# Start-of-layer schedule: placement of the four small parameter loads on the scalar queue, and of weight piece 4 relative to the last four gain chunks

A Trainium2 kernel in raw Bass, reviewed for correctness before it was run.

## The reference

~~~python
import math
import jax, jax.numpy as jnp
from jax import lax
import numpy as np
D_MODEL = 2048
BATCH = 1
SEQ = 256
DEPTH = 2
CHUNK = 64
Q_BLOCK = 128
D_DIFF = D_MODEL // 2
DIFF_HEAD_DIM = 128
DIFF_QK_HALF = DIFF_HEAD_DIM // 2
N_DIFF_HEADS = D_DIFF // DIFF_HEAD_DIM
DIFF_SCALE = 1.0 / math.sqrt(DIFF_QK_HALF)
D_POOL = D_MODEL // 4
POOL_WINDOWS = (2, 4, 8, 16)
N_POOL_GROUPS = len(POOL_WINDOWS)
POOL_GROUP = D_POOL // N_POOL_GROUPS
CONV_CH = D_MODEL // 4
CONV_K = 31
D_IN = 3 * D_DIFF + D_POOL + 2 * CONV_CH
D_MIX = D_DIFF + D_POOL + CONV_CH
D_FF = ((8 * D_MODEL // 3 + 127) // 128) * 128
FFN_CONV_K = 3
RMS_EPS = 1e-6
LN_EPS = 1e-5
kernel_name = "hybrid_diffattn_pool_conformer_convffn"
def rmsnorm(x, g):
    xf = x.astype(jnp.float32)
    y = xf * lax.rsqrt(jnp.mean(xf * xf, axis=-1, keepdims=True) + RMS_EPS)
    return (y * g.astype(jnp.float32)).astype(x.dtype)
def layernorm(x, g, b):
    xf = x.astype(jnp.float32)
    mu = jnp.mean(xf, axis=-1, keepdims=True)
    var = jnp.mean(jnp.square(xf - mu), axis=-1, keepdims=True)
    y = (xf - mu) * lax.rsqrt(var + LN_EPS)
    return (y * g.astype(jnp.float32) + b.astype(jnp.float32)).astype(x.dtype)
def causal_dwconv(x, w, b):
    k = w.shape[0]
    y = lax.conv_general_dilated(
        x, w[:, None, :].astype(x.dtype), window_strides=(1,), padding=[(k - 1, 0)],
        dimension_numbers=("NWC", "WIO", "NWC"), feature_group_count=x.shape[-1])
    return y + b.astype(x.dtype)
def multiscale_pool(u, w_pool, pool_scale):
    bsz, s, _ = u.shape
    ug = u.reshape(bsz, s, N_POOL_GROUPS, POOL_GROUP)
    c = jnp.cumsum(ug.astype(jnp.float32), axis=1)
    t = jnp.arange(s)
    means = []
    for g, w in enumerate(POOL_WINDOWS):
        cg = c[:, :, g]
        lag = jnp.pad(cg, ((0, 0), (w, 0), (0, 0)))[:, :s]
        cnt = jnp.minimum(t + 1, w).astype(jnp.float32)[None, :, None]
        means.append((cg - lag) / cnt)
    pooled = jnp.stack(means, axis=2).astype(u.dtype) - ug
    y = jnp.einsum("bsgc,gcd->bsgd", pooled, w_pool)
    return y.reshape(bsz, s, D_POOL) * pool_scale
def diff_attention(q, k, v, lam, lam_init, head_gain):
    bsz, s, h, _ = q.shape
    nb = s // Q_BLOCK
    slopes = jnp.exp2(-8.0 * (jnp.arange(h, dtype=jnp.float32) + 1.0) / h)
    kpos = jnp.arange(s)
    k1, k2 = k[..., :DIFF_QK_HALF], k[..., DIFF_QK_HALF:]
    qb = q.reshape(bsz, nb, Q_BLOCK, h, 2 * DIFF_QK_HALF).transpose(1, 0, 2, 3, 4)
    def block(args):
        qblk, i = args
        tpos = i * Q_BLOCK + jnp.arange(Q_BLOCK)
        allowed = (kpos // CHUNK)[None, :] <= (tpos // CHUNK)[:, None]
        dist = jnp.abs(tpos[:, None] - kpos[None, :]).astype(jnp.float32)
        bias = jnp.where(allowed[None], -slopes[:, None, None] * dist[None], -jnp.inf)
        def probs(qh, kh):
            sc = jnp.einsum("bqhd,bkhd->bhqk", qh, kh).astype(jnp.float32) * DIFF_SCALE + bias
            return jax.nn.softmax(sc, axis=-1)
        a = probs(qblk[..., :DIFF_QK_HALF], k1) - lam * probs(qblk[..., DIFF_QK_HALF:], k2)
        return jnp.einsum("bhqk,bkhd->bqhd", a.astype(v.dtype), v)
    o = lax.map(block, (qb, jnp.arange(nb)))
    o = o.transpose(1, 0, 2, 3, 4).reshape(bsz, s, h, DIFF_HEAD_DIM)
    of = o.astype(jnp.float32)
    of = of * lax.rsqrt(jnp.mean(of * of, axis=-1, keepdims=True) + RMS_EPS)
    of = of * head_gain.astype(jnp.float32) * (1.0 - lam_init)
    return of.astype(v.dtype).reshape(bsz, s, h * DIFF_HEAD_DIM)
def conformer_conv(c_in, dw_w, dw_b, ln_g, ln_b, pw_w, pw_b):
    a = c_in[..., :CONV_CH] * jax.nn.sigmoid(c_in[..., CONV_CH:])
    a = causal_dwconv(a, dw_w, dw_b)
    a = jax.nn.silu(layernorm(a, ln_g, ln_b))
    return a @ pw_w + pw_b
def setup_inputs(seed: int = 0) -> dict:
    key = jax.random.key(seed)
    ks = jax.random.split(key, 24)
    f32 = jnp.float32
    nrm = lambda k, shape, scale: jax.random.normal(k, shape, f32) * scale
    L = DEPTH
    return {
        "x": jax.random.normal(ks[0], (BATCH, SEQ, D_MODEL), f32),
        "norm_mix": 1.0 + nrm(ks[1], (L, D_MODEL), 0.05),
        "w_in": nrm(ks[2], (L, D_MODEL, D_IN), D_MODEL ** -0.5),
        "lam_q1": nrm(ks[3], (L, DIFF_QK_HALF), 0.1),
        "lam_k1": nrm(ks[4], (L, DIFF_QK_HALF), 0.1),
        "lam_q2": nrm(ks[5], (L, DIFF_QK_HALF), 0.1),
        "lam_k2": nrm(ks[6], (L, DIFF_QK_HALF), 0.1),
        "diff_head_gain": 1.0 + nrm(ks[7], (L, N_DIFF_HEADS, DIFF_HEAD_DIM), 0.05),
        "pool_w": nrm(ks[8], (L, N_POOL_GROUPS, POOL_GROUP, POOL_GROUP), POOL_GROUP ** -0.5),
        "pool_scale": 1.0 + nrm(ks[9], (L, D_POOL), 0.1),
        "conv_dw_w": nrm(ks[10], (L, CONV_K, CONV_CH), CONV_K ** -0.5),
        "conv_dw_b": nrm(ks[11], (L, CONV_CH), 0.02),
        "conv_ln_g": 1.0 + nrm(ks[12], (L, CONV_CH), 0.05),
        "conv_ln_b": nrm(ks[13], (L, CONV_CH), 0.02),
        "conv_pw_w": nrm(ks[14], (L, CONV_CH, CONV_CH), CONV_CH ** -0.5),
        "conv_pw_b": nrm(ks[15], (L, CONV_CH), 0.02),
        "w_out": nrm(ks[16], (L, D_MIX, D_MODEL), D_MIX ** -0.5),
        "norm_ffn": 1.0 + nrm(ks[17], (L, D_MODEL), 0.05),
        "w_ffn_in": nrm(ks[18], (L, D_MODEL, 2 * D_FF), D_MODEL ** -0.5),
        "ffn_conv_w": nrm(ks[19], (L, FFN_CONV_K, D_FF), FFN_CONV_K ** -0.5),
        "ffn_conv_b": nrm(ks[20], (L, D_FF), 0.02),
        "w_ffn_out": nrm(ks[21], (L, D_FF, D_MODEL), D_FF ** -0.5),
        "final_norm": 1.0 + nrm(ks[22], (D_MODEL,), 0.05),
    }
def reference(x, norm_mix, w_in, lam_q1, lam_k1, lam_q2, lam_k2, diff_head_gain,
              pool_w, pool_scale, conv_dw_w, conv_dw_b, conv_ln_g, conv_ln_b,
              conv_pw_w, conv_pw_b, w_out, norm_ffn, w_ffn_in, ffn_conv_w,
              ffn_conv_b, w_ffn_out, final_norm):
    bsz, s, _ = x.shape
    o_k = D_DIFF
    o_v = 2 * D_DIFF
    o_a = 3 * D_DIFF
    o_c = 3 * D_DIFF + D_POOL
    for l in range(DEPTH):
        h = rmsnorm(x, norm_mix[l])
        p = h @ w_in[l]
        q = p[..., :o_k].reshape(bsz, s, N_DIFF_HEADS, DIFF_HEAD_DIM)
        k = p[..., o_k:o_v].reshape(bsz, s, N_DIFF_HEADS, DIFF_HEAD_DIM)
        v = p[..., o_v:o_a].reshape(bsz, s, N_DIFF_HEADS, DIFF_HEAD_DIM)
        a_in = p[..., o_a:o_c]
        c_in = p[..., o_c:]
        lam_init = 0.8 - 0.6 * math.exp(-0.3 * l)
        lam = (jnp.exp(jnp.sum(lam_q1[l].astype(jnp.float32) * lam_k1[l].astype(jnp.float32)))
               - jnp.exp(jnp.sum(lam_q2[l].astype(jnp.float32) * lam_k2[l].astype(jnp.float32)))
               + lam_init)
        y_b = diff_attention(q, k, v, lam, lam_init, diff_head_gain[l])
        y_a = multiscale_pool(a_in, pool_w[l], pool_scale[l])
        y_c = conformer_conv(c_in, conv_dw_w[l], conv_dw_b[l], conv_ln_g[l],
                             conv_ln_b[l], conv_pw_w[l], conv_pw_b[l])
        x = x + jnp.concatenate([y_b, y_a, y_c], axis=-1) @ w_out[l]
        h = rmsnorm(x, norm_ffn[l])
        gu = h @ w_ffn_in[l]
        g = causal_dwconv(gu[..., :D_FF], ffn_conv_w[l], ffn_conv_b[l])
        x = x + (jax.nn.silu(g) * gu[..., D_FF:]) @ w_ffn_out[l]
    return rmsnorm(x, final_norm)
_drawn_inputs = setup_inputs
def setup_inputs(seed=0):
    import zlib
    import numpy as np
    out = dict(_drawn_inputs(seed))
    spreads = {}
    factors = {'conv_dw_b': 3.396, 'conv_ln_b': 7.193, 'conv_pw_b': 4.502, 'ffn_conv_b': 4.652}
    for name, (base, spread) in spreads.items():
        noise = np.random.default_rng([zlib.crc32(name.encode()), seed]).standard_normal(out[name].shape)
        drawn = base * np.exp(spread * noise) if base else spread * noise
        out[name] = __import__('jax').numpy.asarray(drawn.astype(out[name].dtype))
    for name, factor in factors.items():
        out[name] = (out[name] * factor).astype(out[name].dtype)
    return out
~~~

## The kernel before

This version passed the check below.

Parts that the change does not touch are left out, as marked.

~~~python
import math
LAYERS = 2
DM = 2048
S = 256
P = 128
KC = DM // P
NH = 8
HALF = 64
CHUNK = 64
FF = 5504
FC = FF // P
POOL_WINDOWS = (2, 4, 8, 16)
CONV_K = 31
PAD = CONV_K - 1
NT = 4
RING = 4
PB = 8
PIECE = PB * P
A_COLS = (3584, 4096, 2048, 0, 1024, 512, 1536, 2560, 3072)
CV, CG, V0, Q0, K0, Q1, K1, V1, PO = range(9)
A_TILES = (4, 4, 2, 4, 4, 4, 4, 2, 4)
A_BANKS = ((0, 1, 2, 3), (0, 1, 2, 3), (0, 1)) + ((2, 3, 0, 1),) * 4 + ((2, 3), (0, 1, 2, 3))
B_CHUNKS = (12, 13, 14, 15, 0, 1, 2, 3, 8, 9, 10, 11, 4, 5, 6, 7)
CJ = FC // NT
CR = FC - CJ * NT
DP = (FC + 1) // 2
A0 = 0
B0 = A0 + 9 * 8
C0 = B0 + 4 * 8
CT = C0 + CJ * 16
D0 = CT + 12
PIECES = D0 + 4 * DP
assert PIECES % RING == 0
TA = [sum(A_TILES[:g]) for g in range(9)]
TB = sum(A_TILES)
TC = TB + 16
TT = TC + CJ * 8
TD = TT + 2 * NT
TILES = TD + 16
CREDIT = 8
P_NF, P_NN, P_HG, P_PS, P_DW = 0, 16, 32, 40, 44
P_DB = P_DW + 4 * CONV_K
P_LG, P_LB, P_PB = P_DB + 4, P_DB + 8, P_DB + 12
P_FF = P_DB + 16
P_LI = P_FF + 4 * FC
NPAR = P_LI + 2
P_LAM = NPAR
K_ND, K_ID, K_ON, K_IC = 0, 256, 384, 512
NCON = K_IC + 4 * 16
SCORE_AT = (41, 44, 47, 50, 57, 60, 62, 65)
VALUES_AT = (47, 50, 53, 56, 64, 66, 68, 71)
LN_AT = 49
POOL_CHUNKS = 4
STORES = ((4, 2), (6, 2), (8, 2), (10, 2), (0, 4), (12, 2), (14, 2))
FIRST_X = 8
X_LOADS = {0: 0, 2: 1, 4: 2, 8: 3, 12: 4}
def group_ends():
    ends = [(g * 8 + 7, TA[g] + A_TILES[g] - 1) for g in range(9)]
    ends += [(B0 + 8 * g + 7, TB + 4 * g + 3) for g in range(4)]
    for j in range(CJ):
        ends += [(C0 + 16 * j + 7, TC + 8 * j + 3), (C0 + 16 * j + 15, TC + 8 * j + 7)]
    ends += [(CT + 5, TT + NT - 1), (CT + 11, TT + 2 * NT - 1)]
    ends += [(D0 + DP * g + DP - 1, TD + 4 * g + 3) for g in range(4)]
    return ends
ENDS = dict(group_ends())
SLOT_INCS = PIECES - len(ENDS)
def slot_count(idx):
    return idx + 1 - sum(1 for e in ENDS if e <= idx)
def lam_init(l):
    return 0.8 - 0.6 * math.exp(-0.3 * l)
STEPS = {"dve": 211, "loop": 5, "pool": 128}
SEEN = {}
def program(nc, xT, wstream, params, lamv, consts, poolw, pww, outT):
    import concourse.bass as bass
    from concourse import mybir
    from contextlib import ExitStack
    f32, f32r = mybir.dt.float32, mybir.dt.float32r
    ALU, ACT, AX = mybir.AluOpType, mybir.ActivationFunctionType, mybir.AxisListType
    ctx = ExitStack()
    with ctx:
        def sb(name, shape, dt=f32, where=ctx):
            return where.enter_context(nc.sbuf_tensor(name, shape, dt))
        def sem(name):
            return ctx.enter_context(nc.semaphore(name))
        x = sb("x", [P, KC, S])
        xg = sb("xg", [P, KC, 2 * S], f32r)
        raw = sb("raw", [P, RING, PIECE])
        whi = sb("whi", [P, RING, PIECE], f32r)
        wlo = sb("wlo", [P, RING, PIECE], f32r)
        con = sb("con", [P, NCON])
        par = sb("par", [P, NPAR + 1])
# ... lines 92 to 101 left out
        with ExitStack() as mixers:
            mix = sb("mix", [P, KC, 2 * S], f32r, mixers)
            qT = sb("qT", [P, NH, S], f32, mixers)
            kT = sb("kT", [P, NH, S], f32, mixers)
            v = sb("v", [P, 2, NH * P], f32, mixers)
            glu = sb("glu", [P, NT, PAD + S], f32, mixers)
            pw_sb = sb("pw_sb", [P, 4, 4 * P], f32, mixers)
            poolw_sb = sb("poolw_sb", [P, 4, P], f32, mixers)
            E = sb("E", [P, 2, 2, 3 * P], f32, mixers)
            att = sb("att", [P, 3 * P], f32, mixers)
# ... lines 112 to 122 left out
        ps = [ctx.enter_context(nc.psum_tensor(f"bank{b}", [P, 512], f32)) for b in range(8)]
        S0, S1, AT = ps[4], ps[5], ps[6]
        OUT = AT[:, 0:S]
        MISC = ps[7][:, 0:S]
        POOLED = [ps[4][:, 0:S], ps[5][:, 0:S], MISC, ps[6][:, 0:S]]
        HEADS = POOLED
        lam_all = E[:, 0].rearrange("p m k -> p (m k)")
        lam_in, lam_prod = lam_all[:, 0:256], lam_all[:, 256:384]
        negdist, ident, ones = con[:, K_ND:K_ND + S], con[:, K_ID:K_ID + P], con[:, K_ON:K_ON + P]
        raw_landed = [sem(f"raw_landed{s}") for s in range(RING)]
        hi_ready = sem("hi_ready")
        lo_ready = sem("lo_ready")
# ... lines 135 to 153 left out
        x_loaded = [sem(f"x_loaded{s}") for s in range(5)]
        pointwise_landed, poolw_landed = sem("pointwise_landed"), sem("poolw_landed")
        gate_scaled = sem("gate_scaled")
        gated = sem("gated")
# ... lines 158 to 207 left out
        HALVES = 28 + 2 * FC
        HC = 28
        DVE_STEPS, DVE_LOOP = STEPS["dve"], STEPS["loop"]
        POOL_STEPS = STEPS["pool"]
        FFG = CJ + 1
# ... lines 213 to 224 left out
        def _(sp):
            sp.dma_start(par[:, P_NN:P_NN + KC], params[LAYERS][:, 0:KC]).then_inc(gain_loaded, 16)
            first_loads = ((0, 2), (2, 2), (4, 4))
            for s, (c, n) in enumerate(first_loads):
# ... lines 229 to 235 left out
            for s, c in ((3, 8), (4, 12)):
                sp.dma_start(x[:, c:c + 4, :], xT[:, c:c + 4, :]).then_inc(x_loaded[s], 16)
            def load(r, s):
                sp.wait_ge(lo_ready, r * RING + (s - RING + 1))
                sp.dma_start(raw[:, s, :], wstream[bass.ds(r * RING + s, 1), :, :]
                             .rearrange("o p c -> p (o c)")).then_inc(raw_landed[s], 16)
            with sp.Fori(1, LAYERS * PIECES // RING) as r:
                for s in range(RING):
                    load(r, s)
            for s in range(2):
                load(LAYERS * PIECES // RING, s)
            for q, (c, n) in enumerate(STORES):
                if c:
# ... lines 249 to 255 left out
        def _(act):
# ... lines 257 to 261 left out
            act.wait_ge(gain_loaded, 16)
            nc.scalar.activation(credit[:, 0:1], par[:, P_NN:P_NN + 1], ACT.Copy)
            for c in range(FIRST_X):
                if c in X_LOADS:
                    act.wait_ge(x_loaded[X_LOADS[c]], 16)
                gain_hi(c, P_NN)
                if c in (1, 3):
                    s, first = c // 2, 0
# ... lines 270 to 276 left out
            with act.Fori(0, LAYERS) as l:
                def hi(idx, rel, count=None):
                    s = rel % RING
                    act.wait_ge(raw_landed[s], (l * (PIECES // RING) + (idx - s) // RING + 1) * 16
                                if isinstance(idx, int) else count[2])
                    if isinstance(idx, int):
                        old = idx - RING
                        if old < 0:
                            pass
# ... lines 286 to 288 left out
                            act.wait_ge(slot_free, l * SLOT_INCS + slot_count(old))
                    elif count[0] == "tile":
                        act.wait_ge(acc_done, count[1])
                    else:
                        act.wait_ge(slot_free, count[1])
                    nc.scalar.activation(whi[:, s, :], raw[:, s, :], ACT.Copy).then_inc(hi_ready, 1)
                def halves(tile, banks):
                    for i, b in enumerate(banks):
                        act.wait_ge(acc_done, l * TILES + tile + i + 1)
                        nc.scalar.activation(half[:, i, :], ps[b][:, S:2 * S], ACT.Copy).then_inc(half_ready, 1)
                def halves_a(g):
                    before = {CV: None, CG: TA[CG], Q0: None, K0: TA[K0], Q1: TA[Q1], K1: TA[K1], PO: TA[K1] + 4}[g]
                    if before:
                        act.wait_ge(evacuated, l * TILES + before + CREDIT)
                    if g == Q0:
                        act.wait_ge(glu_ready, l + 1)
                    halves(TA[g], A_BANKS[g])
                def residual_hi(g, tile, gains):
                    for i in range(NT):
                        c = 4 * g + i
                        act.wait_ge(evacuated, l * TILES + tile + i + 1 + CREDIT)
                        gain_hi(c, gains)
                def rms(n):
                    act.wait_ge(stat_done, l * 2 + n + 1)
                    w = S + 2 if n == 0 else S
                    nc.scalar.activation(rstd[:, 0:w], ps[4][:, 0:w], ACT.Sqrt, bias=eps[:, 0:1],
                                         scale=1.0 / DM).then_inc(rms_ready, 1)
                hooks = {}
                def at(idx, fn, *args):
                    hooks.setdefault(idx, []).append((fn, args))
                def run(a, b):
                    for idx in range(a, b):
                        hi(idx, idx)
                        for fn, args in hooks.get(idx, ()):
                            fn(*args)
                def small_loads():
                    act.wait_ge(evacuated, l * TILES + CREDIT)
                    act.wait_ge(xg_ready, l * 32 + KC)
                    act.dma_start(par[:, 0:NPAR], params[bass.ds(l, 1)].rearrange("o p n -> p (o n)")) \
                        .then_inc(params_loaded, 16)
                    act.dma_start(lam_in, lamv[bass.ds(l, 1)].partition_broadcast(P)).then_inc(lam_loaded, 16)
                    act.dma_start(pw_sb[:], pww[bass.ds(l, 1)].rearrange("o p c n -> p (o c) n")).then_inc(pointwise_landed, 16)
                    act.dma_start(poolw_sb[:], poolw[bass.ds(l, 1)].rearrange("o p c n -> p (o c) n")).then_inc(poolw_landed, 16)
                def lam_exps():
                    act.wait_ge(params_loaded, (l + 1) * 16)
                    act.wait_ge(lam_dots, l + 1)
                    nc.scalar.activation(sm[:, 0, 0:2], mx[:, 0, 0:2], ACT.Exp).then_inc(lam_exp, 1)
                def sigmoid():
                    act.wait_ge(gate_scaled, l + 1)
                    nc.scalar.activation(half[:], half[:], ACT.Sigmoid).then_inc(gated, 1)
                def ln_mean():
                    act.wait_ge(lnsum_done, l + 1)
                    nc.scalar.activation(y[:, 0, :], MISC, ACT.Copy, scale=1.0 / (4 * P)).then_inc(mean_ready, 1)
                def ln_square():
                    act.wait_ge(centred, l + 1)
                    nc.scalar.activation(y[:], gt[:, :, 0:S], ACT.Square).then_inc(squared, 1)
                def ln_std():
                    act.wait_ge(lnsq_done, l + 1)
                    nc.scalar.activation(y[:, 0, :], MISC, ACT.Sqrt, bias=eps[:, 1:2],
                                         scale=1.0 / (4 * P)).then_inc(lnstd_ready, 1)
                def swish():
                    act.wait_ge(normed, l + 1)
                    for i in range(4):
                        nc.scalar.activation(gt[:, i, 0:S], gt[:, i, 0:S], ACT.Silu, bias=par[:, P_LB + i:P_LB + i + 1],
                                             scale=par[:, P_LG + i:P_LG + i + 1]).then_inc(swish_ready, 1)
                def pw_hi(i):
                    act.wait_ge(pw_done, l * 4 + i + 1)
                    nc.scalar.activation(mix[:, 12 + i, 0:S], MISC, ACT.Identity,
                                         bias=par[:, P_PB + i:P_PB + i + 1]).then_inc(chi_ready, 1)
                def exps(h):
                    act.wait_ge(max_ready, l * NH + h + 1)
                    for b in range(2):
                        for m in range(2):
                            e = E[:, h % 2, m, b * P:P + 2 * P * b]
                            nc.scalar.activation(e, e, ACT.Exp, bias=nmx[:, h, 2 * b + m:2 * b + m + 1],
                                                 accum_out=sm[:, h, 2 * b + m:2 * b + m + 1]).then_inc(exp_ready, 1)
                def scale_first(h):
                    act.wait_ge(norms_ready, l * NH + h + 1)
# ... lines 367 to 384 left out
                    act.wait_ge(head_sq, l * 16 + 8 * q + 8)
                    nc.scalar.activation(hr[:, 4 * q:4 * q + 4, :], hs[:, 4 * q:4 * q + 4, :], ACT.Sqrt,
                                         bias=eps[:, 0:1], scale=1.0 / P).then_inc(head_rms, 1)
                def head_hi(h, region):
                    act.wait_ge(headT_done, l * NH + h + 1)
                    nc.scalar.activation(mix[:, h, 0:S], region, ACT.Copy,
                                         scale=par[:, P_HG + h:P_HG + h + 1]).then_inc(hhi_ready, 1)
                def pool_hi(*tiles):
                    for i in tiles:
                        act.wait_ge(pool_done, l * 4 + i + 1)
                        nc.scalar.activation(mix[:, 8 + i, 0:S], POOLED[i], ACT.Copy,
                                             scale=par[:, P_PS + i:P_PS + i + 1]).then_inc(phi_ready, 1)
                def gate_halves(j, tile, nt):
                    if isinstance(j, int) and j == 0:
                        act.wait_ge(evacuated, l * TILES + TC + CREDIT)
                    else:
                        act.wait_ge(hidden_ready, l * FFG + j)
                    halves(tile, range(nt))
                def gate_taps(j, nt):
                    act.wait_ge(gate_ready, l * FFG + j + 1)
                    for i in range(nt):
                        col = P_FF + (j * NT + i) * 4
                        nc.scalar.activation(y[:, i, :], gt[:, i, 2:S + 2], ACT.Identity,
                                             bias=par[:, bass.ds(col + 3, 1)],
                                             scale=par[:, bass.ds(col + 2, 1)]).then_inc(tap_ready, 1)
                def gate_silu(j, nt):
                    act.wait_ge(taps_done, l * FC + j * NT + nt)
                    nc.scalar.activation(y[:, 0:nt, :], y[:, 0:nt, :], ACT.Silu).then_inc(silu_ready, 1)
                def up_halves(j, tile, nt):
                    act.wait_ge(evacuated, l * TILES + tile + CREDIT)
                    halves(tile, [4 + i for i in range(nt)])
                def hidden_hi(j, nt):
                    act.wait_ge(hid_ready, l * FFG + j + 1)
                    nc.scalar.activation(hidden[:, bass.ds(j * NT, nt), 0:S], half[:, 0:nt, :],
                                         ACT.Copy).then_inc(hidhi_ready, 1)
                at(RING, small_loads)
                at(8, rms, 0)
                at(13, lam_exps)
                for i in range(4):
                    at(LN_AT + 14 + i, pw_hi, i)
                for h in range(NH):
                    n = SCORE_AT[h]
                    at(n + 4, exps, h)
                    at(n + 6, scale_first, h)
                    at(n + 8, copy_attT, h)
                    at(VALUES_AT[h] + 3, head_squares, h)
                at(63, heads_rms, 0)
                at(VALUES_AT[7] + 4, heads_rms, 1)
                at(18, sigmoid)
                at(LN_AT + 3, ln_mean)
                at(LN_AT + 5, ln_square)
                at(LN_AT + 9, ln_std)
                at(LN_AT + 11, swish)
                for h in range(4):
                    at(68 + 2 * h, head_hi, h, MISC)
                    at(79 + h // 2, head_hi, 4 + h, HEADS[h])
                at(77, pool_hi, 0, 1)
                at(78, pool_hi, 2, 3)
                for g in range(9):
                    if g not in (V0, V1):
                        at(8 * g + 9, halves_a, g)
                for g in range(4):
                    at(B0 + 8 * g + 10, residual_hi, g, TB + 4 * g, P_NF)
                at(C0 + 8, rms, 1)
                def pair_hooks(put, j, c, tile, ng, nt):
                    put(c + ng + 2, gate_halves, j, tile, nt)
                    put(c + ng + 3, gate_taps, j, nt)
                    put(c + ng + 5, gate_silu, j, nt)
                    put(c + 2 * ng + 2, up_halves, j, tile + NT, nt)
                    put(c + 2 * ng + 4, hidden_hi, j, nt)
                pair_hooks(at, 0, C0, TC, 8, NT)
                pair_hooks(at, CJ, CT, TT, 6, CR)
                for g in range(2):
                    at(D0 + DP * (g + 1) + 2, residual_hi, g, TD + 4 * g, P_NN)
                act.wait_ge(evacuated, l * TILES + CREDIT - 3)
                hi(2, 2)
                act.wait_ge(evacuated, l * TILES + CREDIT)
                hi(3, 3)
                act.wait_ge(x_loaded[X_LOADS[8]], 16)
                for c in range(FIRST_X, 12):
                    gain_hi(c, P_NN)
                act.wait_ge(x_loaded[X_LOADS[12]], 16)
                for i in range(NT):
                    act.wait_ge(evacuated, l * TILES + CREDIT - 3 + i)
                    square(i)
                for c in range(12, KC):
                    gain_hi(c, P_NN)
                run(4, C0 + 21)
                with act.Fori(1, CJ) as j:
                    own = {}
                    pair_hooks(lambda k, *f: own.setdefault(k, []).append(f), j, 0, j * 8 + TC, 8, NT)
                    for rel in range(5, 21):
                        old = C0 + rel - RING
                        count = (("tile", l * TILES + j * 8 + ENDS[old] + 1) if old in ENDS else
                                 ("slot", l * SLOT_INCS + j * 14 + slot_count(old)))
                        s = (C0 + rel) % RING
                        landed = (l * (PIECES // RING) + j * 4 + (C0 + rel - s) // RING + 1) * 16
                        hi(j, C0 + rel, count=count + (landed,))
                        for f in own.get(rel, ()):
                            f[0](*f[1:])
                run(CT + 5, PIECES + 2)
            nc.scalar.activation(credit[:, 0:1], eps[:, 0:1], ACT.Sqrt)
            for i in range(NT):
                act.wait_ge(evacuated, LAYERS * TILES + CREDIT - 3 + i)
                square(i)
            act.wait_ge(stat_done, 2 * LAYERS + 1)
            nc.scalar.activation(rstd[:, 0:S], ps[0][:, 0:S], ACT.Sqrt, bias=eps[:, 0:1],
                                 scale=1.0 / DM).then_inc(rms_ready, 1)
            act.wait_ge(ssq_part, LAYERS + 1)
            act.wait_ge(xg_ready, 32 * LAYERS + POOL_CHUNKS)
            for c in range(POOL_CHUNKS):
                nc.scalar.activation(x[:, c, :], x[:, c, :], ACT.Copy,
                                     scale=par[:, P_NN + c:P_NN + c + 1]).then_inc(prescaled, 1)
        @block.vector
        def _(dve):
            st = Steps(dve, dve_step)
            step, settle = st.step, st.settle
            step(nc.vector.memset(eps[:, 0:1], 1e-6))
            step(nc.vector.memset(eps[:, 1:2], 1e-5))
            nc.vector.memset(credit[:, 1:2], 0.0).then_inc(evacuated, CREDIT)
            def gain_lo(c, gains, count):
                dve.wait_ge(xhi_ready, count)
                nc.vector.scalar_tensor_tensor(out=xg[:, c, S:2 * S], in0=x[:, c, :],
                                               scalar=par[:, gains + c:gains + c + 1], in1=xg[:, c, 0:S],
                                               op0=ALU.mult, op1=ALU.subtract).then_inc(xg_ready, 1)
            dve.wait_ge(gain_loaded, 16)
            for c in range(FIRST_X):
                gain_lo(c, P_NN, c + 1)
                if c in (1, 3):
                    s, first = c // 2, 0
# ... lines 515 to 521 left out
            START = st.n
            with dve.Fori(0, LAYERS) as l:
                st.rebase(l * DVE_STEPS + START)
                def lo(idx, rel):
                    s = rel % RING
                    dve.wait_ge(hi_ready, l * PIECES + idx + 1)
                    nc.vector.tensor_tensor(wlo[:, s, :], raw[:, s, :], whi[:, s, :], ALU.subtract).then_inc(lo_ready, 1)
                def add_halves(tile, banks, dst, h0):
# ... lines 530 to 643 left out
                W = PAD + S
# ... lines 645 to 702 left out
                def residual(g, tile, first, gains, banks):
                    residual_sums(g, tile, banks)
                    if gains == P_NN and g >= FIRST_X // NT:
                        return
                    for c in range(4 * g, 4 * g + NT):
                        gain_lo(c, gains, l * 32 + KC + first + c + 1)
                def gate_sums(j, tile, h0, nt):
                    add_halves(tile, range(nt), [gt[:, i, 2:] for i in range(nt)], h0)
                    nc.vector.tensor_tensor(gt[:, 0:nt, 2:], gt[:, 0:nt, 2:], rbc(nt), ALU.mult).then_inc(gate_ready, 1)
                def gate_taps(j, nt):
                    for k in (1, 0):
                        for i in range(nt):
# ... lines 715 to 719 left out
                            ins = nc.vector.scalar_tensor_tensor(out=y[:, i, :], in0=gt[:, i, k:k + S],
                                                                 scalar=par[:, bass.ds(col, 1)], in1=y[:, i, :],
                                                                 op0=ALU.mult, op1=ALU.add)
                            if k:
# ... lines 724 to 734 left out
                def hidden_lo(j, nt):
                    dve.wait_ge(hidhi_ready, l * FFG + j + 1)
                    nc.vector.tensor_tensor(hidden[:, bass.ds(j * NT, nt), S:2 * S], half[:, 0:nt, :],
                                            hidden[:, bass.ds(j * NT, nt), 0:S], ALU.subtract).then_inc(hidden_ready, 1)
                def zero_front():
                    step(nc.vector.memset(gt[:, :, 0:2], 0.0))
                    settle()
                hooks = {}
                def at(idx, fn, *args):
                    hooks.setdefault(idx, []).append((fn, args))
                def run(a, b):
                    for idx in range(a, b):
                        lo(idx, idx)
                        for fn, args in hooks.get(idx, ()):
                            fn(*args)
                at(8, inverse_rms, 0)
# ... lines 751 to 764 left out
                for h in range(4):
                    at(68 + 2 * h, head_lo, h, MISC)
                    at(79 + h // 2, head_lo, 4 + h, HEADS[h])
                for n in range(31):
                    at(19 + n, conv, 2 * n, 2 * n + 2)
                for g in (CV, CG):
                    at(8 * g + 9, evac_c, g)
                for g in (V0, V1):
                    at(8 * g + 9, evac_v, g)
                for g in (Q0, K0, Q1, K1):
                    at(8 * g + 9, evac_qk, g)
                at(73, evac_pool)
                at(74, windows)
                at(74, pooled, (0, sums2[:, 0, :]), (1, sums4))
                at(76, pool_lo, 0, 1)
                at(76, scale_heads, 1)
                at(75, pooled, (2, win0[:, 0, :]), (3, win1[:, 1, :]))
                at(78, pool_lo, 2, 3)
                for g in range(4):
                    at(B0 + 8 * g + 10, residual, g, TB + 4 * g, 0, P_NF, [4 * (g % 2) + i for i in range(NT)])
                at(C0 + 8, inverse_rms, 1)
                at(C0 + 9, zero_front)
                def pair_hooks(put, j, c, tile, ng, nt):
                    h0 = j * 8 + HC
                    put(c + ng + 2, gate_sums, j, tile, h0, nt)
                    put(c + ng + 4, gate_taps, j, nt)
                    put(c + 2 * ng + 2, up_sums, j, tile + NT, h0 + nt, nt)
                    put(c + 2 * ng + 3, hidden_product, j, nt)
                    put(c + 2 * ng + 4, hidden_lo, j, nt)
                pair_hooks(at, 0, C0, TC, 8, NT)
                pair_hooks(at, CJ, CT, TT, 6, CR)
                for g in range(3):
                    at(D0 + DP * (g + 1) + 2, residual, g, TD + 4 * g, 16, P_NN, [4 * (g % 2) + i for i in range(NT)])
                lo(2, 2)
                lo(3, 3)
                for c in range(FIRST_X, KC):
                    gain_lo(c, P_NN, l * 32 + c + 1)
                run(4, C0 + 21)
                before = st.n
                with dve.Fori(1, CJ) as j:
                    st.rebase(l * DVE_STEPS + START + before + (j - 1) * DVE_LOOP)
                    own = {}
                    pair_hooks(lambda k, *f: own.setdefault(k, []).append(f), j, 0, j * 8 + TC, 8, NT)
                    for rel in range(5, 21):
                        lo(j * 16 + C0 + rel, C0 + rel)
                        for f in own.get(rel, ()):
                            f[0](*f[1:])
                SEEN["loop"] = st.n
                st.rebase(l * DVE_STEPS + START)
                st.n = before + (CJ - 1) * DVE_LOOP
                run(CT + 5, PIECES + 2)
                residual_sums(3, TD + 12, [4 + i for i in range(NT)])
                SEEN["dve"] = st.n
            dve.wait_ge(rms_ready, 2 * LAYERS + 1)
            nc.vector.reciprocal(rstd[:, 0:S], rstd[:, 0:S]).then_inc(rstd_ready, 1)
            dve.wait_ge(rstd_ready, 2 * LAYERS + 1)
            for c in range(POOL_CHUNKS, KC):
                nc.vector.scalar_tensor_tensor(out=x[:, c, :], in0=x[:, c, :], scalar=par[:, P_NN + c:P_NN + c + 1],
                                               in1=rstd[:, 0:S], op0=ALU.mult, op1=ALU.mult).then_inc(final_scaled, 1)
        @block.gpsimd
        def _(pool):
            st = Steps(pool, pool_step)
            step, settle = st.step, st.settle
            def hold_waits():
                settle()
                step(nc.gpsimd.tensor_tensor(held[:, 1:2], held[:, 0:1], held[:, 0:1], ALU.mult))
            step(nc.gpsimd.memset(held[:], 0.0))
            settle()
            def square_sum(chunks, done, wait):
                for c in range(chunks):
                    wait(c)
                    dst = ssq[:] if c == 0 else sq[:, c % 2, :]
                    step(nc.gpsimd.tensor_tensor(dst, x[:, c, :], x[:, c, :], ALU.mult))
# ... lines 838 to 848 left out
            START = st.n
            with pool.Fori(0, LAYERS) as l:
# ... lines 851 to 899 left out
                W = PAD + S
# ... lines 901 to 906 left out
                nc.gpsimd.tensor_tensor(win1[:, 1, 15:W], win0[:, 1, 15:W], win0[:, 1, 7:W - 8],
                                        ALU.add).then_inc(windowed, 1)
                square_sum(KC, ssq_ready, lambda c: pool.wait_ge(evacuated, l * TILES + TB + c + 1 + CREDIT))
                pool.wait_ge(ssq_ready, l * 2 + 2)
                pool.wait_ge(stat_done, l * 2 + 2)
# ... lines 912 to 918 left out
        def _(pe):
            with pe.Fori(0, LAYERS) as l:
# ... lines 921 to 924 left out
                hooks = {}
                def at(idx, fn, *args):
                    hooks.setdefault(idx, []).append((fn, args))
                def arrived(idx, j=None):
                    pe.wait_ge(lo_ready, l * PIECES + idx + 1)
                def group(piece0, tile, free, banks, nk, moving, ready=None, rel0=None, hook=True):
                    nt = len(banks)
# ... lines 932 to 934 left out
                    for p in range(npieces):
                        s = (rel0 + p) % RING
                        arrived(piece0 + p)
                        mine = blocks[PB * p:PB * p + PB]
# ... lines 939 to 954 left out
                def v_group(piece0, tile, free, banks):
                    for p in range(8):
                        s = (piece0 + p) % RING
                        arrived(piece0 + p)
                        order = [(kk, t) for kk in range(2) for t in range(2)]
                        if p == 7:
                            order.sort(key=lambda o: o[1])
                        for n, (kk, t) in enumerate(order):
# ... lines 963 to 970 left out
                            nc.tensor.matmul(bank, xh, wl, start=False, stop=False)
                            last = nc.tensor.matmul(bank, xl, wh, start=False, stop=k == KC - 1)
                            if k == KC - 1:
                                last.then_inc(acc_done, 1)
                            elif n == 3:
# ... lines 976 to 995 left out
                def pointwise(d):
                    if d == 0:
                        pe.wait_ge(pointwise_landed, (l + 1) * 16)
                        pe.wait_ge(swish_ready, l * 4 + 4)
                    else:
                        pe.wait_ge(mixc_ready, l * 4 + d)
                    for c in range(4):
                        last = mm(MISC, pw_sb[:, c, d * P:d * P + P], gt[:, c, 0:S], c == 0, c == 3)
                    last.then_inc(pw_done, 1)
                def scores(h):
# ... lines 1006 to 1042 left out
                def pool_products(*tiles):
                    pe.wait_ge(poolw_landed, (l + 1) * 16)
                    for i in tiles:
                        pe.wait_ge(pooled_ready, l * 6 + (3 if i < 2 else 6))
# ... lines 1047 to 1050 left out
                        elif i == 3:
                            pe.wait_ge(head_sq, l * 16 + 16)
                        mm(POOLED[i], poolw_sb[:, i, :], half[:, i, :]).then_inc(pool_done, 1)
                at(5, stats, 0)
                at(LN_AT, ln_sum)
# ... lines 1056 to 1065 left out
                for h in range(4):
                    at(65 + 2 * h, transpose_head, h, MISC)
                    at(76 + h // 2, transpose_head, 4 + h, HEADS[h])
                at(C0 + 5, stats, 1)
                def x_moving(k):
                    return xg[:, k, :]
# ... lines 1072 to 1074 left out
                for g in range(9):
# ... lines 1076 to 1078 left out
                    else:
                        group(8 * g, TA[g], free, A_BANKS[g], KC, x_moving, x_from(0) if g == 0 else None)
                    for i, b in enumerate(A_BANKS[g]):
                        last_tile[b] = TA[g] + i + 1
# ... lines 1083 to 1090 left out
                for g in range(4):
                    tile = TB + 4 * g
                    free = [TA[PO] + i + 1 if g == 0 else 0 if g == 1 else tile + i + 1 - 8 for i in range(4)]
                    group(B0 + 8 * g, tile, free, [4 * (g % 2) + i for i in range(4)], KC,
                          lambda k: mix[:, B_CHUNKS[k], :], mix_ready if g == 0 else None)
                group(C0, TC, [TC + i + 1 - 8 for i in range(4)], range(4), KC, x_moving,
                      x_from(1))
                pe.wait_ge(rstd_ready, l * 2 + 2)
                group(C0 + 8, TC + 4, [TC + 4 + i + 1 - 8 for i in range(4)], range(4, 8), KC, x_moving)
                with pe.Fori(1, CJ) as j:
                    for u in range(2):
                        tile = TC + 4 * u
                        group(j * 16 + C0 + 8 * u, 0, [j * 8 + (tile + i + 1 - 8) for i in range(4)],
                              range(4 * u, 4 * u + 4), KC, x_moving, rel0=C0 + 8 * u, hook=False)
                for u in range(2):
                    group(CT + 6 * u, 0, [TT - 8 + 4 * u + i + 1 for i in range(CR)], range(4 * u, 4 * u + CR),
                          KC, x_moving)
                with pe.Fori(0, 2) as d:
                    for u in range(2):
# ... lines 1110 to 1122 left out
def lay_out(a):
    import numpy as np
    f = np.float32
    xT = np.ascontiguousarray(a["x"][0].T.reshape(KC, P, S).transpose(1, 0, 2))
    def blocks(w, cols, chunks):
        nt = cols[1] // P
# ... lines 1129 to 1134 left out
    for l in range(LAYERS):
        every = list(range(KC))
        for c in A_COLS:
            stream.append(blocks(a["w_in"][l], (c, 512), every))
# ... lines 1139 to 1151 left out
    for l in range(LAYERS):
        q = params[l]
        q[:, P_NF:P_NF + KC] = col(a["norm_ffn"][l])
        q[:, P_NN:P_NN + KC] = col(a["norm_mix"][l + 1] if l + 1 < LAYERS else a["final_norm"])
        q[:, P_HG:P_HG + NH] = a["diff_head_gain"][l].T
        q[:, P_PS:P_PS + 4] = col(a["pool_scale"][l])
# ... lines 1158 to 1164 left out
        q[:, P_FF:P_LI] = ff.T.reshape(FC, P, 4).transpose(1, 0, 2).reshape(P, -1)
    params[LAYERS, :, 0:KC] = col(a["norm_mix"][0])
    lamv = np.stack([a["lam_q1"], a["lam_k1"], a["lam_q2"], a["lam_k2"]], 1).reshape(LAYERS, -1)
    consts = np.zeros((P, NCON), f)
# ... lines 1169 to 1172 left out
    for i, w in enumerate(POOL_WINDOWS):
        consts[:, K_IC + 16 * i:K_IC + 16 * i + 16] = 1.0 / np.minimum(np.arange(16) + 1, w)
    poolw = np.ascontiguousarray(a["pool_w"].transpose(0, 2, 1, 3))
    pww = np.ascontiguousarray(a["conv_pw_w"].reshape(LAYERS, 4, P, 4 * P).transpose(0, 2, 1, 3))
    return dict(xT=xT, wstream=wstream, params=params, lamv=np.ascontiguousarray(lamv), consts=consts,
                poolw=poolw, pww=pww)
def kernel(**inputs):
    import numpy as np
# ... lines 1181 to 1185 left out
    aps = [nc.dram_tensor(n, v.shape, mybir.dt.from_np(v.dtype), kind="ExternalInput").ap() for n, v in arrays.items()]
    outT = nc.dram_tensor("outT", (P, KC, S), mybir.dt.float32, kind="ExternalOutput").ap()
# ... lines 1188 to 1191 left out
~~~

## The change

At the start of each layer the scalar engine used to issue four small DMAs back to back behind piece 4, after all sixteen normalised chunks were ready. The change splits them into four hooks behind pieces 6, 7, 10 and 12, so they compete less with the weight stream. It also splits weight piece 4 into its high and low parts before chunks 12 to 15 are gain-scaled, on both the scalar and vector engines. Piece 4 needs only chunks 8 and 9, so the tensor engine should receive it sooner.

~~~diff
--- before.py
+++ after.py
@@ -320,16 +320,21 @@
                     for idx in range(a, b):
                         hi(idx, idx)
                         for fn, args in hooks.get(idx, ()):
                             fn(*args)
-                def small_loads():
+                def load_params():
                     act.wait_ge(evacuated, l * TILES + CREDIT)
                     act.wait_ge(xg_ready, l * 32 + KC)
                     act.dma_start(par[:, 0:NPAR], params[bass.ds(l, 1)].rearrange("o p n -> p (o n)")) \
                         .then_inc(params_loaded, 16)
+                def load_lam():
                     act.dma_start(lam_in, lamv[bass.ds(l, 1)].partition_broadcast(P)).then_inc(lam_loaded, 16)
-                    act.dma_start(pw_sb[:], pww[bass.ds(l, 1)].rearrange("o p c n -> p (o c) n")).then_inc(pointwise_landed, 16)
-                    act.dma_start(poolw_sb[:], poolw[bass.ds(l, 1)].rearrange("o p c n -> p (o c) n")).then_inc(poolw_landed, 16)
+                def load_pointwise():
+                    act.dma_start(pw_sb[:], pww[bass.ds(l, 1)].rearrange("o p c n -> p (o c) n")) \
+                        .then_inc(pointwise_landed, 16)
+                def load_poolw():
+                    act.dma_start(poolw_sb[:], poolw[bass.ds(l, 1)].rearrange("o p c n -> p (o c) n")) \
+                        .then_inc(poolw_landed, 16)
                 def lam_exps():
                     act.wait_ge(params_loaded, (l + 1) * 16)
                     act.wait_ge(lam_dots, l + 1)
                     nc.scalar.activation(sm[:, 0, 0:2], mx[:, 0, 0:2], ACT.Exp).then_inc(lam_exp, 1)
@@ -416,9 +421,10 @@
                 def hidden_hi(j, nt):
                     act.wait_ge(hid_ready, l * FFG + j + 1)
                     nc.scalar.activation(hidden[:, bass.ds(j * NT, nt), 0:S], half[:, 0:nt, :],
                                          ACT.Copy).then_inc(hidhi_ready, 1)
-                at(RING, small_loads)
+                for idx, load in ((6, load_params), (7, load_lam), (10, load_pointwise), (12, load_poolw)):
+                    at(idx, load)
                 at(8, rms, 0)
                 at(13, lam_exps)
                 for i in range(4):
                     at(LN_AT + 14 + i, pw_hi, i)
@@ -466,11 +472,12 @@
                 act.wait_ge(x_loaded[X_LOADS[12]], 16)
                 for i in range(NT):
                     act.wait_ge(evacuated, l * TILES + CREDIT - 3 + i)
                     square(i)
+                run(4, 5)
                 for c in range(12, KC):
                     gain_hi(c, P_NN)
-                run(4, C0 + 21)
+                run(5, C0 + 21)
                 with act.Fori(1, CJ) as j:
                     own = {}
                     pair_hooks(lambda k, *f: own.setdefault(k, []).append(f), j, 0, j * 8 + TC, 8, NT)
                     for rel in range(5, 21):
@@ -796,11 +803,14 @@
                 for g in range(3):
                     at(D0 + DP * (g + 1) + 2, residual, g, TD + 4 * g, 16, P_NN, [4 * (g % 2) + i for i in range(NT)])
                 lo(2, 2)
                 lo(3, 3)
-                for c in range(FIRST_X, KC):
+                for c in range(FIRST_X, 12):
                     gain_lo(c, P_NN, l * 32 + c + 1)
-                run(4, C0 + 21)
+                run(4, 5)
+                for c in range(12, KC):
+                    gain_lo(c, P_NN, l * 32 + c + 1)
+                run(5, C0 + 21)
                 before = st.n
                 with dve.Fori(1, CJ) as j:
                     st.rebase(l * DVE_STEPS + START + before + (j - 1) * DVE_LOOP)
                     own = {}
~~~

## The check

The check is the build for the chip, then a run in the instruction-level simulator with its race detector on. The run must end, and the outputs must be finite and agree with the reference within bounds. The ways it can end:

A. it passes
B. a data race: two accesses to the same memory (SBUF, PSUM or DRAM) that nothing orders, a PSUM bank conflict among them
C. a semaphore race: a wait that different increments can meet, or an increment or clear that is not ordered with a wait and can change what the wait sees
D. deadlock or hang: instructions wait on each other for ever, whether the build finds the cycle, the simulator stops, or the run times out
E. NaN or inf turns up in an output or on the way
F. wrong values: finite, but they differ from the reference by more than the check allows
G. a read of memory that was never written or still holds another tile's data, or an access out of bounds
H. the build refuses the kernel: no space, an operand or instruction that the hardware rules do not allow, or a check of the builder such as low-precision accumulation
I. the chip stops the program with an error

## The review, before the run

The change alters order on two queues and leaves the arithmetic alone. The risks are a circular wait, a load that overwrites live data, and a consumer that relied on the old position.

**Circular wait around piece 4.** ACT now runs `hi(4)` before `gain_hi(12..15)`. `hi(4)` waits for `raw_landed[0]` and for `slot_free >= l*SLOT_INCS + slot_count(0)`, which is one increment into the layer.
- PE gives that increment after piece 0, which needs `lo(0)`, chunks 0 and 1, and banks 0 to 3 free. In layer 0, pieces 0 and 1 and chunks 0 to 7 are handled before the loop. In layer 1 they come from `run(CT + 5, PIECES + 2)` and the D-phase residuals of groups 0 and 1. None of this needs chunks 12 to 15.
- The second load into raw slot 0 needs `lo_ready >= 1`, already given.
- DVE makes the matching move. `lo(4)` waits for `hi_ready >= l*PIECES + 5`, then `gain_lo(12)` waits for `xhi_ready >= l*32 + 13`. ACT produces these in the same order, so the two queues cannot cross.
- A piece holds eight blocks, two chunks by four tiles. Chunks 12 and 13 are first needed at piece 6, and both queues finish them before piece 5.

**Circular wait around the loads.** `load_params` follows `hi(6)` and waits for `xg_ready >= l*32 + KC`. DVE reaches that count before `lo(5)`. `hi(7)` needs piece 3 consumed, which is long supplied. `lam_exps` at 13 needs both the parameters and the lambda data, issued at 6 and 7. A DVE hook that waits on `lam_loaded` is safe from index 5 to index 13. Only a hook at index 4 would now block `gain_lo(12..15)` and close a cycle. The DVE hook list is partly left out. Such a hook would have stalled on DMA latency directly behind the old load, and its result is wanted only at 13, so index 4 is unlikely. This deserves the least trust.

**Overwriting `par`.** The old P_NN gains are read by `gain_hi` on ACT and `gain_lo` on DVE. `gain_lo` waits for `xhi_ready` and then increments `xg_ready`, so sixteen increments prove both readers done for every chunk. The wait stays directly before the DMA. P_LAM lies outside `par[:, 0:NPAR]`.

**Overwriting the mixer buffers.** `E`, `pw_sb` and `poolw_sb` are allocated in the scoped mixer stack, whose space the FFN `hidden` buffer probably reuses. The `evacuated >= l*TILES + CREDIT` wait proves that every previous-layer matmul finished. The three later loads lost no guard: they follow `load_params` on the same queue, after that wait. Earlier-layer PE reads are covered by the same count.

**Consumers.** `pointwise` waits for `pointwise_landed`, and `pool_products` waits for `poolw_landed`, each at `(l + 1) * 16` with one DMA per layer. ACT uses of the new parameters come after the `params_loaded` wait at 13; hooks 8 and 9 (`rms`, `halves_a`) do not read `par`. Lambda lands in `E[:, 0]`, which scores touch only from about piece 41. Moving the DMAs later cannot bypass a semaphore wait, including one passed on through another engine.

**Slot reuse.** `hi(4)` holds until PE has released slot 0, and `lo(4)` follows `hi(4)`, so `whi` and `wlo` are both protected. SP refills a raw slot only after `lo_ready`.

**Counts.** `hi_ready`, `lo_ready`, `xhi_ready` and `xg_ready` keep the same totals and relative order, each with a single producing engine. `gain_lo` and `lo` use no step counter, so `STEPS` and the loop rebases hold.

**Statistics.** The ACT squares still precede `hi(4)`, so the PE stats hook at 5 and `rms` at 8 get their inputs as before.

**Python.** Hooks are registered before `run(4, 5)`, `at` stores the function object, and the loop name `load` does not touch SP's `load`. Indices 4 and 5 are each run once per layer. Shapes, dtypes, initialisation and numerics are unchanged.

Chances: A 0.92, B 0.02, C 0.01, D 0.03, E 0.002, F 0.006, G 0.006, H 0.005, I 0.001.

Forecast: A.

## The result

The version passed the check.

## Why

The run ended without a race, a hang or a wrong value. The reasons below are read from the code. No run with a part left out is shown, so each slip named here is not run.

**The parameter load had to leave index 4.** On ACT, `run(4, 5)` now stands before `for c in range(12, KC): gain_hi(c, P_NN)`. Every hook at index 4 therefore runs before chunks 12 to 15 are scaled. `load_params` waits for `xg_ready` at `l * 32 + KC`, which is sixteen chunks into the layer, and only twelve can be ready there. Had `at(RING, small_loads)` stayed, ACT would wait at index 4 for DVE's `gain_lo(12)`. That step waits for `xhi_ready` at `l * 32 + 13`, which ACT's `gain_hi(12)` gives later on the same queue. Nothing could move. At index 6 the wait comes after all four gains on ACT, and DVE makes its four before `lo(5)`.

**Piece 4 can go first.** `hi(4)` reuses the slot of piece 0, and `slot_count(0)` is 1, so it needs one release. Piece 0 uses chunks 0 and 1, ready long before. A piece holds eight blocks, four tiles by two chunks, so piece 4 covers chunks 8 and 9, which both queues have finished. Pulling many more pieces forward would fail. `hi(10)` needs `slot_count(6)`, seven releases, and the seventh follows piece 6, which reads chunks 12 and 13. With the loads at index 6, even `run(4, 7)` in that place would stop at `load_params`.

**The gains in `par`.** The load of `par[:, 0:NPAR]` overwrites the P_NN columns that `gain_hi` and `gain_lo` read. `gain_lo` begins with `dve.wait_ge(xhi_ready, count)` and increments `xg_ready` when done, so sixteen increments cover the readers on both engines. Without that wait the DMA could overtake DVE's `gain_lo`. ACT's queue order does not hold DVE back.

**The mixer buffers.** The wait for `evacuated` at `l * TILES + CREDIT` covers every accumulation tile of the layer before. It stands in `load_params`, and also earlier on the same queue, directly before `hi(3, 3)`. `load_lam`, `load_pointwise` and `load_poolw` come after both, so dropping the wait from three of the four functions removed no ordering.

**The consumers.** `pointwise` waits for `pointwise_landed`, `pool_products` for `poolw_landed`, and `lam_exps` for `params_loaded`, each at `(l + 1) * 16`. Each load still runs once per layer on its own semaphore, so the counts hold for both layers. A later issue lets no consumer past its wait early, and ACT issues the parameter load, at 6, before `lam_exps` waits for it at 13.

**The counters.** `lo` and `gain_lo` increment `lo_ready` and `xg_ready` directly and do not call `step`. The DVE step total of 211 and its rebases are therefore untouched.

The evidence does not settle where the engine that makes `lam_dots` waits for `lam_loaded`. Such a wait on DVE at index 4 would have blocked `gain_lo(12)` and closed a cycle. The run ended, so no such cycle is there. Nothing shown tells whether the new order is faster.

## On a chip

The pass says nothing of the time gained. The DMA skill page states that transfers issued from SP and ACT run on the same 16 DMA engines and interleave, so how far spreading the four loads relieves the weight stream has to be measured. No chip run is shown.

## The review in hindsight

The forecast was right. The deciding step was the count in "DVE reaches that count before `lo(5)`", together with the finding that a DVE wait for the lambda data is safe from index 5 to index 13 and would close a cycle at index 4. That named the chief danger that the printed lines leave open and where it would sit; the passing run ruled it out.

One real gap remains. The review checked the move of piece 4 and the move of the loads separately and did not say that the first forces `load_params` off index 4. With the old hook at index 4, ACT would have waited for sixteen gains with four of its own still behind it. The matching order on DVE was given as the reason the queues "cannot cross". That is sound, but by the lines shown `hi(4)` asks only for a slot release and a landed piece, so the match serves speed more than safety; the body of `gain_hi` is left out.

The guard on the mixer buffers was credited to `load_params` alone, though the same wait already stands before `hi(3, 3)`.

## What to carry to other kernels

When a loop that runs hooks is split and part of it moves ahead of other work, list every hook at the moved indices and check that none waits, directly or through another engine, for the work now behind it. When one function with a guard is cut into several, find for each piece an earlier wait on the same queue that still covers it. For a load that overwrites a table, count the increments that prove every reader is done, including readers on other engines.
